# A change to a kernel

A Trainium2 kernel in raw Bass. Each change is traced through the code before it is run; then its result is given, and at the end why.

## The inputs

From the reference program:

~~~python
D_MODEL = 1024
BATCH = 1
SEQ = 256
DEPTH = 2
GRID_W = 64
CTX_LEN = 256
EPS = 1e-6
GLA_HEADS = 4
GLA_DV = D_MODEL // 2 // GLA_HEADS
GLA_DK = GLA_DV // 2
GLA_RANK = 16
GLA_NORMALIZER = 16.0
GLA_CHUNK = 64
CONV_CH = D_MODEL // 2
CONV_WIDTH = 31
ATT_HEAD_DIM = 128
ATT_HEADS = D_MODEL // ATT_HEAD_DIM
ATT_KV_HEADS = max(1, ATT_HEADS // 4)
ATT_BLOCK = 128
ROPE_THETA = 10000.0
MOE_GROUPS = 4
MOE_EXPERTS_PER_GROUP = 4
MOE_EXPERTS = MOE_GROUPS * MOE_EXPERTS_PER_GROUP
MOE_TOP_K = 2
MOE_HIDDEN = D_MODEL // 2
N_EVEN = (DEPTH + 1) // 2
N_ODD = DEPTH // 2
EVEN_SPLITS = [GLA_HEADS * GLA_DK, GLA_HEADS * GLA_DK, GLA_HEADS * GLA_DV, GLA_HEADS * GLA_DV,
               GLA_RANK, GLA_RANK, CONV_CH, CONV_CH]
EVEN_IN = int(sum(EVEN_SPLITS))
EVEN_MIX = GLA_HEADS * GLA_DV + CONV_CH
ODD_IN = (ATT_HEADS + 2 * ATT_KV_HEADS) * ATT_HEAD_DIM
ODD_MIX = ATT_HEADS * ATT_HEAD_DIM
kernel_name = "hybrid_gla_conv_gqa_hmoe_dit"
~~~

The reference program's inputs, by name, type and shape:

~~~text
x: float32 [1, 256, 1024]
c: float32 [1, 1024]
ctx: float32 [1, 256, 1024]
c_ctx: float32 [1024]
ada_w: float32 [2, 1024, 6144]
ada_b: float32 [2, 6144]
even_w_in: float32 [1, 1024, 2592]
even_dec_w_f: float32 [1, 16, 256]
even_dec_b_f: float32 [1, 256]
even_dec_w_b: float32 [1, 16, 256]
even_dec_b_b: float32 [1, 256]
even_gla_norm_g: float32 [1, 128]
even_conv_w: float32 [1, 31, 1, 512]
even_conv_b: float32 [1, 512]
even_conv_norm_g: float32 [1, 512]
even_conv_norm_b: float32 [1, 512]
even_w_out: float32 [1, 1024, 1024]
odd_w_in: float32 [1, 1024, 1536]
odd_q_norm_g: float32 [1, 128]
odd_k_norm_g: float32 [1, 128]
odd_w_out: float32 [1, 1024, 1024]
moe_w_group: float32 [2, 1024, 4]
moe_b_group: float32 [2, 4]
moe_w_router: float32 [2, 1024, 4, 4]
moe_b_router: float32 [2, 4, 4]
moe_w_gate: float32 [2, 16, 1024, 512]
moe_w_up: float32 [2, 16, 1024, 512]
moe_w_down: float32 [2, 16, 512, 1024]
final_norm_g: float32 [1024]
~~~

## The kernel

This version passes the check below. Parts that the changes do not touch are left out, as marked.

~~~python
from contextlib import ExitStack
import numpy as np
import concourse.bass as bass
from concourse import mybir
ALU = mybir.AluOpType
ACT = mybir.ActivationFunctionType
F32 = mybir.dt.float32
I32 = mybir.dt.int32
U32 = mybir.dt.uint32
AX_X = mybir.AxisListType.X
P = 128
D = 1024
KC = D // P
NT = 4
NLAT = 2
H_GLA, DK, DV = 4, 64, 128
CHUNK = 64
NCH = NT * P // CHUNK
RANK = 16
CONV_CH, TAPS = 512, 31
HALO = TAPS // 2
SEG = 256 + 2 * HALO
NPT = CONV_CH // P
HEADS, KV, HD = 8, 2, 128
NEXP, EPG = 16, 4
HID = 512
HC = HID // P
CAP = (128, 64)
MAXOV = 7
assert all(2 * n * P // cap - 1 == MAXOV for n, cap in zip((NT, NLAT), CAP))
NTL = NEXP + MAXOV + 1
EPS = 1e-6
SLOTS = 6
BW = KC * 512
GRID_W = 64
GATE_BANK = (6, 3)
ADA1 = (0, 1, 3, 4, 2, 5)
C_ID, C_LO, C_UP, C_ONE, C_TRI, C_COS, C_SIN = 0, 128, 256, 384, 512, 640, 768
C_EPS, C_W4, C_E, C_OVI, C_TOK, C_SEL = 896, 897, 901, 917, 933, 937
C_THR = 939
C_SUM = C_THR + 2 * MAXOV
C_END = C_SUM + NEXP + EPG
A_Q, A_K, A_V, A_R, A_U, A_MIX = 0, 1024, 2048, 4096, 6144, 6144 + NPT * 2 * SEG
A_END = A_MIX + 4096
M_H2, M_XG, M_XT, M_HID, M_HT, M_Y, M_SM = 0, 2048, 4096, 6144, 7168, 8192, 10240
O_Q, O_KV, O_QT, O_KT, O_P, O_PT, O_O = 0, 2048, 4096, 6144, 7168, 8192, 10240
def constant_table():
    t = np.zeros((P, C_END), np.float32)
    r = np.arange(P)
    same = (r[:, None] // CHUNK) == (r[None, :] // CHUNK)
    t[:, C_ID:C_ID + P] = np.eye(P)
    t[:, C_LO:C_LO + P] = same & (r[:, None] <= r[None, :])
    t[:, C_UP:C_UP + P] = same & (r[:, None] >= r[None, :])
    t[:, C_ONE:C_ONE + P] = 1.0
    t[:, C_TRI:C_TRI + P] = r[:, None] < r[None, :]
    for i in range(NEXP + EPG):
        t[i::32, C_SUM + i] = 1.0
    for r2 in range(2):
        t[r2::32, C_SEL + r2] = 1.0
    tok = np.arange(NLAT * P)
    pairs = HD // 4
    inv = (np.float32(10000.0) ** (-np.arange(pairs, dtype=np.float32) / np.float32(pairs))).astype(np.float32)
    ang = np.concatenate([(tok // GRID_W).astype(np.float32)[:, None] * inv,
                          (tok % GRID_W).astype(np.float32)[:, None] * inv], axis=-1)
    for j in range(NLAT):
        t[:, C_COS + 64 * j:C_COS + 64 * j + 64] = np.cos(ang[j * P:(j + 1) * P])
        t[:, C_SIN + 64 * j:C_SIN + 64 * j + 64] = np.sin(ang[j * P:(j + 1) * P])
    t[:, C_EPS] = EPS
    t[:, C_W4:C_W4 + 4] = [4, 3, 2, 1]
    t[:, C_E:C_E + NEXP] = np.arange(NEXP)
    t[:, C_OVI:C_OVI + 16] = np.arange(16)
    t[:, C_TOK:C_TOK + NT] = r[:, None] + P * np.arange(NT)[None, :]
    for l in range(2):
        t[:, C_THR + MAXOV * l:C_THR + MAXOV * (l + 1)] = CAP[l] * np.arange(1, MAXOV + 1)
    return t
def weight_stream():
    out = [("ada", 0, n) for n in range(4)] + [("ein", 0, "cg")] + [("ada", 0, n) for n in range(4, 12)]
    out += [("ein", 0, n) for n in ("ca", "qk", "v", "r")]
    out += [("ada", 1, 2 * s + h) for s in ADA1 for h in range(2)]
    out += [("eout", 0, 0), ("eout", 0, 1)]
    for l in range(2):
        out += [("g", l, 0), ("u", l, 0)]
        for e in range(1, NEXP):
            out += [("g", l, e), ("u", l, e), ("d", l, e - 1)]
        out += [("d", l, NEXP - 1)]
        if l == 0:
            out += [("oin", 0, 2), ("oin", 0, 0), ("oin", 0, 1), ("oout", 0, 0), ("oout", 0, 1)]
    return out
def hybrid_dit(nc, A, out):
    stream = weight_stream()
    at = {b: i for i, b in enumerate(stream)}
    ctx = ExitStack()
    with ctx:
        def sb(name, shape, dt=F32):
            return ctx.enter_context(nc.sbuf_tensor(name, shape, dt))
        sems = {}
        def sem(name):
            if name not in sems:
                sems[name] = ctx.enter_context(nc.semaphore(name))
            return sems[name]
        ring = sb("ring", [P, SLOTS, BW])
        x = sb("x", [P, NT, D])
        hT = sb("hT", [P, KC, 512])
        gb = sb("gb", [P, 4, D])
        mla = sb("mla", [P, 2048])
        ar = sb("ar", [P, A_END])
        cst = sb("cst", [P, C_END])
        modT = sb("modT", [P, 2, 4, KC, 2])
        cpar = sb("cpar", [P, NPT, 35])
        c_cols = sb("c_cols", [P, 2, KC])
        silu_c = sb("silu_c", [P, KC, 32])
        bias_cols = sb("bias_cols", [P, 2, 4, KC])
        ss = sb("ss", [P, 16])
        rstd = sb("rstd", [P, 16])
# ... lines 115 to 117 left out
        ps = ctx.enter_context(nc.psum_tensor("ps", [P, 8, 512], F32))
        h2_rows = nc.dram_tensor("h2_rows", (NT * P, D), F32, kind="Internal").ap()
        y_rows = nc.dram_tensor("y_rows", ((NEXP + MAXOV) * P, D), F32, kind="Internal").ap()
# ... lines 121 to 136 left out
        xn = view(A_R, 2, D)
        u_in = view(A_U, NPT, 2, SEG)
        mix = view(A_MIX, 8, 512)
        z_all = ar[0:33, A_MIX:A_MIX + 512]
# ... lines 141 to 160 left out
        def small(n):
            o = moff[0]
            moff[0] += n
            assert moff[0] <= A_END
            return ar[:, o:o + n]
        w_rt, r_bias = ar[:, M_XG:M_XG + KC * 32], ar[:, M_XG + KC * 32:M_XG + KC * 32 + 20]
        lg = small(NT * 20)
        R = {k: small(NT * n) for k, n in dict(
# ... lines 169 to 184 left out
        def arrived(eng, i):
            eng.wait_ge(sem(f"block_in{i % SLOTS}"), 16 * (i // SLOTS + 1))
        def blk(i):
            return ring[:, i % SLOTS, :].rearrange("p (c n) -> p c n", c=KC)
        UNITS = [(k, n) for k, c in (("cg", 4), ("ca", 4), ("qk", 4), ("z", 1), ("v", 4), ("r", 4)) for n in range(c)]
        OUNITS = [("kv", j) for j in range(NT)] + [(k, j) for k in ("q0", "q1") for j in range(NLAT)]
        N_SMALL = 10
        SEQ = ([4, 5, 6, 7, 0, 1, 2, 3], [7, 6, 5, 4, 3, 2, 1, 0])
        def taken_count(u):
            eng = "dve" if UNITS[u][0] == "ca" else "act"
            return eng, sum(1 for v in UNITS[:u + 1] if (v[0] == "ca") == (eng == "dve"))
        def wait_proj(eng, u):
            kind, n = UNITS[u]
            if n == 3:
                eng.wait_ge(sem("block_used"), at["ein", 0, kind] + 1)
            else:
                eng.wait_ge(sem("proj"), sum(1 for v in UNITS[:u + 1] if v[1] != 3))
        def oproj_last(u):
            return u + 1 == len(OUNITS) or OUNITS[u + 1][0] != OUNITS[u][0]
        def wait_oproj(eng, u):
            if oproj_last(u):
                eng.wait_ge(sem("block_used"), at["oin", 0, {"kv": 2, "q0": 0, "q1": 1}[OUNITS[u][0]]] + 1)
            else:
                eng.wait_ge(sem("oproj"), sum(1 for v in range(u + 1) if not oproj_last(v)))
# ... lines 209 to 224 left out
        OV_XT, OV_XGT, OV_GU, OV_SILU, OV_HID, OV_HT, OV_HIDT, OV_D, OV_Y = range(1, 10)
        OV_STEPS = OV_Y
        def xgt_copy(l, p, k):
            n = CAP[l]
            return (xgT[:, p, 4 * k:4 * k + 4, 0:n],
                    ps[:, 3 + k, 0:4 * n].rearrange("p (c n) -> p c n", c=4))
        def hid_width(l):
            return HID if l == 0 else HID // 2
        def y_copy(l, p, k):
            if l == 0:
                return yb[:, p, 512 * k:512 * k + 512], ps[:, 5 + k, :]
            return yb[64 * k:64 * k + 64, p, 0:512], ps[64 * k:64 * k + 64, 5 + k, :]
# ... lines 237 to 243 left out
        def y_free(eng, l, e, p):
            if not (isinstance(e, int) and e < 2 and l == 0):
                eng.wait_ge(sem(f"y_stored{p}"), (8 * e - 8 * p) if l == 0 else 128 + 16 * e - 16 * p)
        def gate_unit(l, s, r, h):
            return (4 * (s // 3) + 2 * r + h) if l == 0 else 8 + 2 * (s // 3) + h
        def gate_slot(l, s, r):
            return (2 * (s // 3) + r) if l == 0 else s // 3
        def xn_of(k):
            return view(O_O, 2, D) if k == 2 else xn
        NORM = {(0, 0): (0, NT), (0, 1): (1, NT), (1, 0): (2, NT), (1, 1): (3, NLAT)}
        MS = {0: 1, 1: 2, 2: 3, 3: 7}
        NBASE = {0: 0, 1: NT, 2: 2 * NT, 3: 3 * NT}
        @block.sync
        def _(sp):
            def src(b):
                kind, l, n = b
                if kind == "ada":
                    return A["ada_w"][l, :, n * 512:(n + 1) * 512].rearrange("(p c) n -> p c n", c=KC)
                if kind == "ein":
                    o = {"qk": 0, "v": 512, "r": 1024, "ca": 1568, "cg": 2080}[n]
                    return A["even_w_in"][0, :, o:o + 512].rearrange("(p c) n -> p c n", c=KC)
                if kind in ("eout", "oout"):
# ... lines 266 to 270 left out
            def expert_src(kind, l, e):
                if kind == "d":
                    return A["moe_w_down"][l, e, :, :].rearrange("(p c) n -> p (c n)", c=HC)
                return A["moe_w_gate" if kind == "g" else "moe_w_up"][l, e, :, :].rearrange(
                    "(p c) n -> p (c n)", c=KC)
# ... lines 276 to 320 left out
        def _(pe):
            def mm(o, l, r, start=True, stop=True):
                return nc.tensor.matmul(o, l, r, start=start, stop=stop)
            def ada_product(o, i):
                for c in range(KC):
                    g = c % 4
                    m = mm(o[32 * g:32 * g + 32, :], silu_c[:, c, :], blk(i)[:, c, :], c < 4, c >= 4)
                m.then_inc(sem("block_used"), 1)
            def gate_broadcast(l, s):
                b = GATE_BANK[l]
                for r in ((0, 1) if l == 0 else (0,)):
                    for h in range(2):
                        k = gate_unit(l, s, r, h)
                        if k >= 2:
                            pe.wait_ge(sem("gate_taken"), k - 1)
# ... lines 336 to 339 left out
                        m = mm(ps[:, b + h, :], cst[0:1, C_ONE:C_ONE + P],
                               bias_row[:, s // 3, h * 512:(h + 1) * 512], False, True)
                        m.then_inc(sem("gate_rows"), 1)
            def mod_columns(o, b):
                for c in range(KC):
                    m = mm(o[:, 2 * c:2 * c + 2], modrow[:, b, c::KC], cst[:, C_SEL:C_SEL + 2])
                m.then_inc(sem("mod_cols"), 1)
            def ada0(sections):
                for s in sections:
                    first = 0 if s < 2 else 4
                    for h in range(2):
                        n = 2 * s + h
                        i = at["ada", 0, n]
                        arrived(pe, i)
                        if n >= 2:
                            pe.wait_ge(sem("ada_added"), n - 1)
                        ada_product(ps[:, first + n % 2, :], i)
                    pe.wait_ge(sem("ada_added"), 2 * s + 2)
                    k = {0: 0, 1: 1, 2: 2, 3: 2, 4: 3, 5: 4}[s]
                    if k >= 1:
                        pe.wait_ge(sem("mod_taken"), k)
                    if s in (2, 5):
                        gate_broadcast(0, s)
                    else:
                        if s == 3:
                            pe.wait_ge(sem("gate_taken"), 4)
                        mod_columns(ps[:, 2 if s < 2 else 6, :], s % 2)
            def ada1(pair):
                for q in range(2):
                    for h in range(2):
                        m = 4 * pair + 2 * q + h
                        i = at["ada", 1, 2 * ADA1[2 * pair + q] + h]
                        arrived(pe, i)
                        if m >= 2:
                            pe.wait_ge(sem("ada_added"), 12 + m - 1)
                        if pair and m % 4 == 0:
                            pe.wait_ge(sem("mod_taken"), 4 + 2 * pair)
                        ada_product(ps[:, 4 + h, :], i)
                if pair < 2:
                    pe.wait_ge(sem("ada_added"), 12 + 4 * pair + 4)
                    for q in range(2):
                        mod_columns(ps[:, 4, 16 * q:16 * q + 16], q)
            def norm(l, w):
                k, n = NORM[l, w]
                for j in range(n):
                    q = NBASE[k] + j
                    pe.wait_ge(sem("xn_ready"), q + 1)
                    for h in range(2):
                        b = (2 * j + h) % 4
                        if q >= 2:
                            pe.wait_ge(sem("hT_act" if h == 0 else "hT_dve"), q - 1)
                        for cc in range(4):
                            m = nc.tensor.transpose(ps[:, b, cc * P:(cc + 1) * P], xn_of(k)[:, j % 2, 4 * h + cc::KC], ident)
                        m.then_inc(sem("xnT"), 1)
                pe.wait_ge(sem("hT_act"), NBASE[k] + n)
                pe.wait_ge(sem("hT_dve"), NBASE[k] + n)
            def even_in():
                for u, (kind, n) in enumerate(UNITS):
                    b = u % 4
                    if u >= 4:
                        eng, c = taken_count(u - 4)
                        pe.wait_ge(sem("proj_taken_" + eng), c)
                    if (kind, n) == ("ca", 0):
                        ada0(range(2, 6))
                        pe.wait_ge(sem("small_in"), 16 * N_SMALL)
                        for i in range(NPT):
                            m = mm(ps[:, 4, 64 * i:64 * i + 35], par_rows[:, i * P:(i + 1) * P], cst[0:35, C_ID:C_ID + 35])
                        m.then_inc(sem("par_ps"), 1)
                    if kind == "z":
                        pe.wait_ge(sem("small_in"), 16 * N_SMALL)
                        for c in range(KC):
                            m = mm(ps[0:32, b, :], w_z[:, c, :], hT[:, c, :], c == 0, c == KC - 1)
                        m.then_inc(sem("proj"), 1)
                        continue
                    i = at[("ein", 0, kind)]
                    if n == 0:
                        arrived(pe, i)
                    for c in range(KC):
                        if kind == "v":
                            m = mm(ps[:, b, :], hT[:, c, n * P:(n + 1) * P], blk(i)[:, c, :], c == 0, c == KC - 1)
                        else:
                            m = mm(ps[:, b, :], blk(i)[:, c, n * P:(n + 1) * P], hT[:, c, :], c == 0, c == KC - 1)
                    m.then_inc(sem("block_used" if n == 3 else "proj"), 1)
                    if (kind, n) == ("v", 3):
                        pe.wait_ge(sem("z_ready"), 2)
                        pe.wait_ge(sem("gate_taken"), 8)
                        for j in range(NT):
                            m = mm(ps[:, 4 + j, :], z_all[:, j * P:(j + 1) * P], dec_w)
                            m.then_inc(sem("gate_lin"), 1)
            def conv_norm():
                eng, c = taken_count(len(UNITS) - 1)
                pe.wait_ge(sem("proj_taken_" + eng), c)
                pe.wait_ge(sem("conv_done"), NPT * TAPS)
                for i in range(NPT):
                    m = mm(ps[:, 0, :], ones, mix[:, 4 + i, :], i == 0, i == NPT - 1)
                m.then_inc(sem("cn_sum"), 1)
                pe.wait_ge(sem("cn_sq"), NPT)
                for i in range(NPT):
                    m = mm(ps[:, 1, :], ones, sq4[:, i, :], i == 0, i == NPT - 1)
                m.then_inc(sem("cn_sum"), 1)
            def gla():
                pe.wait_ge(sem("la_ready"), NT)
                for pt in range(2):
                    for d in range(2):
                        for j in range(NT):
                            m = mm(ps[:, 4 + 2 * pt + d, j * P:(j + 1) * P],
                                   la[:, j, d * 256 + pt * P:d * 256 + pt * P + P],
                                   cst[:, (C_LO, C_UP)[d]:(C_LO, C_UP)[d] + P])
                        m.then_inc(sem("cum"), 1)
                pe.wait_ge(sem("cn_scaled"), NPT)
                for pt in range(2):
                    if pt:
                        pe.wait_ge(sem("o_taken"), 2)
                    for d in range(2):
                        pe.wait_ge(sem("ke_ready"), 2 * pt + d + 1)
                        for j in range(NT):
                            m = nc.tensor.transpose(ps[:, 2 + d, j * P:(j + 1) * P], k_e[:, d, j * P:(j + 1) * P], ident)
                        m.then_inc(sem("keT"), 1)
                    if pt:
                        pe.wait_ge(sem("att_masked"), 4)
                    for d in range(2):
                        pe.wait_ge(sem("ketok_ready"), 2 * pt + (1 if d == 0 else 2))
                        for n in range(NCH):
# ... lines 463 to 512 left out
            def even_out():
                pe.wait_ge(sem("conv_ready"), NPT)
                pe.wait_ge(sem("o_taken"), 4)
                i = at["eout", 0, 0]
# ... lines 517 to 532 left out
            def rows_and_router(l):
# ... lines 534 to 557 left out
                M = R["MM"]
# ... lines 559 to 570 left out
            def do_xt(l, p):
                n = CAP[l]
                for c in range(KC):
                    m = nc.tensor.transpose(ps[:, 3 + c // 4, (c % 4) * n:(c % 4 + 1) * n], xg[0:n, p, c * P:(c + 1) * P],
                                            ident[0:n, 0:n])
                return m
# ... lines 577 to 621 left out
            def hidden_t(l, e, p):
                pe.wait_ge(sem("hid_ready"), NEXP * l + e + 1)
                if not (isinstance(e, int) and e == 0 and l == 0):
                    pe.wait_ge(sem("hidT_ready"), NEXP * l + e)
                do_hidden_t(l, p).then_inc(sem("hidT_ps"), 1)
# ... lines 627 to 701 left out
                def score(u):
                    h, j = u // 2, u % 2
                    if u >= 3:
                        pe.wait_ge(sem("prob_exp"), u - 2)
                    mm(ps[:, u % 3, :], qhT[:, h, j * P:(j + 1) * P], khT[:, h // 4, :]).then_inc(sem("score_ps"), 1)
# ... lines 707 to 729 left out
                m.then_inc(sem("oh_ps"), 1)
            pe.wait_ge(sem("silu_ready"), 1)
            pe.wait_ge(sem("consts_in"), 16)
            ada0(range(2))
            pe.wait_ge(sem("mod_taken"), 2)
            norm(0, 0)
            even_in()
            conv_norm()
            gla()
            even_out()
            pe.wait_ge(sem("res_taken"), 2 * NT)
            norm(0, 1)
            rows_and_router(0)
            experts(0)
            overflow(0)
            gate_broadcast(1, 2)
            gate_broadcast(1, 5)
            pe.wait_ge(sem("gate_taken"), 12)
            pe.wait_ge(sem("combined"), NT)
            norm(1, 0)
            odd_mixer()
            pe.wait_ge(sem("oh_taken"), HEADS)
            out_proj(1, [at["oout", 0, 0], at["oout", 0, 1]], lambda c, j: ohT[:, c, j * P:(j + 1) * P], NLAT, 2 * NT)
            pe.wait_ge(sem("res_taken"), 2 * NT + 2 * NLAT)
            norm(1, 1)
            rows_and_router(1)
            experts(1)
            overflow(1)
        @block.scalar
        def _(act):
            chain = [0]
            def link(ins):
                chain[0] += 1
                ins.then_inc(sem("act_chain"), 1)
                act.wait_ge(sem("act_chain"), chain[0])
            A_ = nc.scalar.activation
            def gates(l):
                for s in (2, 5):
                    for r in ((0, 1) if l == 0 else (0,)):
                        for h in range(2):
                            act.wait_ge(sem("gate_rows"), gate_unit(l, s, r, h) + 1)
                            A_(gb[:, gate_slot(l, s, r), h * 512:(h + 1) * 512], ps[:, GATE_BANK[l] + h, :], ACT.Copy)\
                                .then_inc(sem("gate_taken"), 1)
            def ada1_rows(pair):
                for q in range(2):
                    for h in range(2):
                        act.wait_ge(sem("block_used"), at["ada", 1, 2 * ADA1[2 * pair + q] + h] + 1)
                        if pair == 0:
                            act.wait_ge(sem("cum"), 4)
                        else:
                            act.wait_ge(sem("mod_cols"), 4 + 2 * pair)
                        A_(modrow[:, q, h * 512:(h + 1) * 512], ps[:, 4 + h, :], ACT.Copy).then_inc(sem("ada_added"), 1)
            def squares(n, count, wait):
                for j in range(n):
                    wait(j)
                    if count + j >= 1:
                        act.wait_ge(sem("sq_done"), count + j)
                    A_(ps[:, 6:8, :].rearrange("p a b -> p (a b)"), x[:, j, :], ACT.Square, accum_out=ss[:, j:j + 1])\
                        .then_inc(sem("sq_done"), 1)
            def root(k):
                act.wait_ge(sem("ms_ready"), MS[k])
                A_(rstd[:, 0:NT], ss[:, 8:8 + NT], ACT.Sqrt).then_inc(sem("root_done"), 1)
            def norm(l, w, wait=lambda j: None):
                k, n = NORM[l, w]
                squares(n, NBASE[k], wait)
                root(k)
                if k == 0:
                    act.wait_ge(sem("mod_taken"), 2)
                for j in range(n):
                    q = NBASE[k] + j
                    act.wait_ge(sem("xnT"), 2 * q + 1)
                    for cc in range(4):
                        r = 0 if j < NLAT else 1
                        ins = A_(hT[:, cc, j * P:(j + 1) * P], ps[:, (2 * j) % 4, cc * P:(cc + 1) * P], ACT.Identity,
                                 bias=modT[:, l, 2 * w, cc, r:r + 1], scale=modT[:, l, 2 * w + 1, cc, r:r + 1])
                    ins.then_inc(sem("hT_act"), 1)
# ... lines 806 to 818 left out
            def router(l):
                act.wait_ge(sem("g_shift"), l + 1)
                A_(R["gx"][:, 0:4 * NORM[l, 1][1]], R["ge"][:, 0:4 * NORM[l, 1][1]], ACT.Exp).then_inc(sem("g_exp"), 1)
                act.wait_ge(sem("e_shift"), l + 1)
                A_(R["ex"][:, 0:NORM[l, 1][1]], R["dd"][:, 0:NORM[l, 1][1]], ACT.Exp).then_inc(sem("e_exp"), 1)
            def xgt_half(l, e, p):
                act.wait_ge(sem("xgT_ps"), NEXP * l + e + 1)
                wait_expert(act, "u", l, e - 2)
                A_(*xgt_copy(l, p, 0), ACT.Copy).then_inc(sem("xgT_act"), 1)
            def silu(l, e, p):
                wait_expert(act, "g", l, e)
                if not (isinstance(e, int) and e < 2 and l == 0):
                    act.wait_ge(sem("hidT_ps"), NEXP * l + e - 1)
                A_(hid[:, p, 0:hid_width(l)], ps[:, 0, 0:hid_width(l)], ACT.Silu).then_inc(sem("silu_done"), 1)
            def y_half(l, e, p):
                wait_expert(act, "d", l, e)
                y_free(act, l, e, p)
                A_(*y_copy(l, p, 0), ACT.Copy).then_inc(sem("y_act"), 1)
                act.wait_ge(sem("y_act"), NEXP * l + e + 1)
                act.wait_ge(sem("y_dve"), NEXP * l + e + 1)
                store_y(l, e, p, sem(f"y_stored{p}"))
            def experts(l):
                xgt_half(l, 0, 0)
                silu(l, 0, 0)
                xgt_half(l, 1, 1)
                def step(e, p, last=False):
                    silu(l, e, p)
                    if not last:
                        xgt_half(l, e + 1, 1 - p)
                    y_half(l, e - 1, 1 - p)
                step(1, 1)
                with act.Fori(0, NEXP // 2 - 2) as t:
                    step(2 * t + 2, 0)
                    step(2 * t + 3, 1)
                step(NEXP - 2, 0)
                step(NEXP - 1, 1, last=True)
                y_half(l, NEXP - 1, 1)
            def overflow(l):
                n = act.value_load(ov_n, min_val=0, max_val=MAXOV)
                for p in range(2):
                    act.wait_ge(sem(f"y_stored{p}"), 128 if l == 0 else 128 + 256)
                with act.If(n > 0):
                    with act.Fori(0, n) as t:
                        act.wait_ge(sem(f"ov_step{l}"), OV_STEPS * t + OV_GU)
                        A_(hid[:, 0, 0:hid_width(l)], ps[:, 0, 0:hid_width(l)], ACT.Silu).then_inc(sem(f"ov_step{l}"), 1)
                        act.wait_ge(sem(f"ov_step{l}"), OV_STEPS * t + OV_Y)
                        store_y(l, t + NEXP, 0, sem(f"ov_stored{l}"))
                        act.wait_ge(sem(f"ov_stored{l}"), 16 * (l + 1) * t + 16 * (l + 1))
                act.sem_inc(sem("y_complete"), 1)
            def even_in():
                for u, (kind, n) in enumerate(UNITS):
                    if kind == "ca":
                        if n == 0:
                            gates(0)
                        continue
                    wait_proj(act, u)
                    b = ps[:, u % 4, :]
                    if kind == "cg":
                        ins = A_(mix[:, 4 + n, :], b, ACT.Sigmoid)
                    elif kind == "qk":
                        ins = A_((qT if n < 2 else kT)[:, n % 2, :], b, ACT.Copy, scale=float(DK) ** -0.5 if n < 2 else 1.0)
                    elif kind == "z":
                        ins = A_(z_all[0:32, :], ps[0:32, u % 4, :], ACT.Copy)
                    elif kind == "v":
                        ins = A_(v_tok[:, n, :], b, ACT.Copy)
                    else:
                        ins = A_(rT[:, n, :], b, ACT.Silu)
                    ins.then_inc(sem("proj_taken_act"), 1)
                    if kind == "z":
                        act.wait_ge(sem("proj_taken_act"), taken_count(u)[1])
                        act.sem_inc(sem("z_ready"), 1)
                    if (kind, n) == ("v", 3):
                        for j in range(NT):
                            act.wait_ge(sem("gate_lin"), j + 1)
                            A_(la[:, j, :], ps[:, 4 + j, :], ACT.Abs).then_inc(sem("la_act"), 1)
                        for k, (f, s, bias) in enumerate(((ACT.Exp, -1.0, 0.0), (ACT.Ln, 1.0, 1.0))):
                            for j in range(NT):
                                act.wait_ge(sem("la_act"), NT * k + j + 1)
                                A_(la[:, j, :], la[:, j, :], f, scale=s, bias=cst[:, C_ONE:C_ONE + 1] if bias else 0.0)\
                                    .then_inc(sem("la_act"), 1)
            def conv_norm():
                for i in range(NPT):
                    act.wait_ge(sem("cn_centred"), i + 1)
                    A_(sq4[:, i, :], mix[:, 4 + i, :], ACT.Square).then_inc(sem("cn_sq"), 1)
                act.wait_ge(sem("cn_sum"), 2)
                A_(ps[:, 2, :], ps[:, 1, :], ACT.Sqrt, scale=1.0 / CONV_CH, bias=eps).then_inc(sem("cn_root"), 1)
                for i in range(NPT):
                    act.wait_ge(sem("cn_scaled"), i + 1)
                    A_(mix[:, 4 + i, :], mix[:, 4 + i, :], ACT.Silu, scale=cpar[:, i, 32:33], bias=cpar[:, i, 33:34])\
                        .then_inc(sem("conv_ready"), 1)
            def gla():
# ... lines 910 to 996 left out
            def head_out(h):
                act.wait_ge(sem("oh_ps"), h + 1)
                A_(ohT[:, h, :], ps[:, 5 + h % 2, 0:256], ACT.Copy).then_inc(sem("oh_taken"), 1)
# ... lines 1000 to 1013 left out
            overflow(0)
            gates(1)
            norm(1, 0, lambda j: act.wait_ge(sem("combined"), j + 1))
            odd_mixer()
# ... lines 1018 to 1029 left out
        def _(dve):
            chain = [0]
            def link(ins):
                chain[0] += 1
                ins.then_inc(sem("dve_chain"), 1)
                dve.wait_ge(sem("dve_chain"), chain[0])
            V = nc.vector
            def mod_column(l, k, cols):
                V.scalar_tensor_tensor(modT[:, l, k, :, :], cols.rearrange("p (c r) -> p c r", r=2),
                                       float(k % 2), bias_cols[:, l, k, :].unsqueeze(2).to_broadcast([P, KC, 2]),
                                       ALU.add, ALU.add).then_inc(sem("mod_taken"), 1)
            def ada0(sections):
                for s in sections:
                    first = 0 if s < 2 else 4
                    for h in range(2):
                        n = 2 * s + h
                        dve.wait_ge(sem("block_used"), at["ada", 0, n] + 1)
                        if s >= 2:
                            if s - 2 in (2, 5):
                                dve.wait_ge(sem("gate_rows"), gate_unit(0, s - 2, 1, 1) + 1)
                            else:
                                dve.wait_ge(sem("mod_cols"), {0: 0, 1: 1, 3: 2, 4: 3}[s - 2] + 1)
                        V.tensor_copy(modrow[:, s % 2, h * 512:(h + 1) * 512], ps[:, first + n % 2, :]).then_inc(sem("ada_added"), 1)
                    if s not in (2, 5):
                        k = {0: 0, 1: 1, 3: 2, 4: 3}[s]
                        dve.wait_ge(sem("mod_cols"), k + 1)
                        if k == 0:
                            dve.wait_ge(sem("bias_cols0_in"), 32)
                        elif k == 2:
                            dve.wait_ge(sem("bias_cols_in"), 16 * 6)
                        mod_column(0, k, ps[:, 2 if s < 2 else 6, 0:16])
            def ada1_columns(pair):
                dve.wait_ge(sem("mod_cols"), 4 + 2 * pair + 2)
                for q in range(2):
                    mod_column(1, 2 * pair + q, ps[:, 4, 16 * q:16 * q + 16])
            def mean_square(n, width, count):
                V.tensor_scalar(ss[:, 8:8 + n], ss[:, 0:n], 1.0 / width, EPS, ALU.mult, ALU.add)\
                    .then_inc(sem("ms_ready"), 1)
                dve.wait_ge(sem("root_done"), count)
                link(V.reciprocal(rstd[:, 0:n], rstd[:, 0:n]))
            def norm(l, w):
                k, n = NORM[l, w]
                dve.wait_ge(sem("sq_done"), NBASE[k] + n)
                mean_square(n, D, MS[k])
                def half(j):
                    q = NBASE[k] + j
                    r = 0 if j < NLAT else 1
                    dve.wait_ge(sem("xnT"), 2 * q + 2)
                    for cc in range(4):
                        ins = V.tensor_scalar(hT[:, 4 + cc, j * P:(j + 1) * P], ps[:, (2 * j + 1) % 4, cc * P:(cc + 1) * P],
                                              modT[:, l, 2 * w + 1, 4 + cc, r:r + 1], modT[:, l, 2 * w, 4 + cc, r:r + 1],
                                              ALU.mult, ALU.add)
                    ins.then_inc(sem("hT_dve"), 1)
                for j in range(n):
                    if j >= 2:
                        dve.wait_ge(sem("xnT"), 2 * (NBASE[k] + j) - 2)
                    V.tensor_scalar(xn_of(k)[:, j % 2, :], x[:, j, :], rstd[:, j:j + 1], None, ALU.mult)\
                        .then_inc(sem("xn_ready"), 1)
                    if j:
                        half(j - 1)
                half(n - 1)
# ... lines 1091 to 1093 left out
                def r(name):
                    return R[name][:, 0:n]
                def r4(name):
                    return R[name][:, 0:4 * n].rearrange("p (j k) -> p j k", k=4)
                def r16(name):
                    return R[name][:, 0:16 * n].rearrange("p (j k) -> p j k", k=16)
                def b4(name):
                    return R[name][:, 0:n].unsqueeze(2).to_broadcast([P, n, 4])
                def first_one(dst, name):
                    w4 = cst[:, C_W4:C_W4 + 4].unsqueeze(1).to_broadcast([P, n, 4])
                    link(V.tensor_tensor(r4("sc"), r4(name), w4, ALU.mult))
                    link(V.tensor_reduce(r("mx"), r4("sc"), AX_X, ALU.max))
                    link(V.tensor_tensor(r4(dst), r4("sc"), b4("mx"), ALU.is_equal))
# ... lines 1107 to 1129 left out
                def r12(name):
                    return R[name][:, 0:2 * n].rearrange("p (k j) -> p k j", k=2)
                def r32(name):
                    return R[name].rearrange("p (k j e) -> p k j e", k=2, e=16)[:, :, 0:n, :]
                def over_experts(ap):
                    return ap.unsqueeze(1).unsqueeze(1).to_broadcast([P, 2, n, 16])
# ... lines 1136 to 1174 left out
                link(V.scalar_tensor_tensor(r12("py"), r12("tile"), float(cap), r12("sl"), ALU.mult, ALU.add))
                V.tensor_copy(posy.rearrange("p (k j) -> p k j", k=2)[:, :, 0:n], r12("py")).then_inc(sem("positions"), 1)
# ... lines 1177 to 1200 left out
            def xgt_half(l, e, p):
                dve.wait_ge(sem("xgT_ps"), NEXP * l + e + 1)
                wait_expert(dve, "u", l, e - 2)
                V.tensor_copy(*xgt_copy(l, p, 1)).then_inc(sem("xgT_dve"), 1)
            def hidden(l, e, p):
                dve.wait_ge(sem("silu_done"), NEXP * l + e + 1)
                wait_expert(dve, "u", l, e)
                hw = hid_width(l)
                V.tensor_tensor(hid[:, p, 0:hw], hid[:, p, 0:hw], ps[:, 1, 0:hw], ALU.mult).then_inc(sem("hid_ready"), 1)
            def hidden_t(l, e, p):
                dve.wait_ge(sem("hidT_ps"), NEXP * l + e + 1)
                wait_expert(dve, "d", l, e - 2)
                hw = hid_width(l)
                V.tensor_copy(hidT[:, p, :, :].rearrange("p a b -> p (a b)")[:, 0:hw], ps[:, 2, 0:hw])\
                    .then_inc(sem("hidT_ready"), 1)
            def y_half(l, e, p):
                wait_expert(dve, "d", l, e)
                y_free(dve, l, e, p)
                V.tensor_copy(*y_copy(l, p, 1)).then_inc(sem("y_dve"), 1)
# ... lines 1220 to 1223 left out
                def step(e, p, last=False):
                    hidden_t(l, e - 1, 1 - p)
                    hidden(l, e, p)
                    if not last:
                        xgt_half(l, e + 1, 1 - p)
                    y_half(l, e - 1, 1 - p)
# ... lines 1230 to 1251 left out
                        V.tensor_copy(*y_copy(l, 0, 0))
                        V.tensor_copy(*y_copy(l, 0, 1))\
                            .then_inc(sem(f"ov_step{l}"), 1)
            def combine(l):
                for j in range(NORM[l, 1][1]):
                    b = j % 2
                    dve.wait_ge(sem(f"yg_in{b}"), 32 * (2 * l + j // 2 + 1))
                    slot = (2 + (0 if j < NLAT else 1)) if l == 0 else 1
                    link(V.tensor_scalar(yg[:, b, 0, :], yg[:, b, 0, :], w1[:, j:j + 1], None, ALU.mult))
                    link(V.scalar_tensor_tensor(yg[:, b, 0, :], yg[:, b, 1, :], w2[:, j:j + 1], yg[:, b, 0, :],
                                                ALU.mult, ALU.add))
                    link(V.tensor_tensor(yg[:, b, 0, :], yg[:, b, 0, :], gb[:, slot, :], ALU.mult))
                    V.tensor_tensor(x[:, j, :], x[:, j, :], yg[:, b, 0, :], ALU.add).then_inc(sem("combined"), 1)
                dve.wait_ge(sem("combined"), NT if l == 0 else NT + NLAT)
            def residual(l, n_tiles, base):
                for h in range(2):
                    for j in range(n_tiles):
                        u = n_tiles * h + j
                        slot = (0 if j < NLAT else 1) if l == 0 else 0
                        wait_res(dve, l, u)
                        V.tensor_tensor(res[:, u % 2, :], ps[:, u % 4, :], gb[:, slot, h * 512:(h + 1) * 512], ALU.mult)\
                            .then_inc(sem("res_taken"), 1)
                        dve.wait_ge(sem("res_taken"), base + u + 1)
                        V.tensor_tensor(x[:, j, h * 512:(h + 1) * 512], x[:, j, h * 512:(h + 1) * 512], res[:, u % 2, :],
                                        ALU.add).then_inc(sem("x_added"), 1)
                dve.wait_ge(sem("x_added"), base + 2 * n_tiles)
            def conv():
                for n in range(NPT):
                    u = UNITS.index(("ca", n))
                    wait_proj(dve, u)
                    dve.wait_ge(sem("proj_taken_act"), n + 1)
                    if n == 0:
                        dve.wait_ge(sem("margins"), 1)
                    V.tensor_tensor(u_in[:, n, :, HALO:HALO + 256], ps[:, u % 4, :].rearrange("p (s t) -> p s t", s=2),
                                    mix[:, 4 + n, :].rearrange("p (s t) -> p s t", s=2), ALU.mult)\
                        .then_inc(sem("proj_taken_dve"), 1)
                dve.wait_ge(sem("proj_taken_dve"), NPT)
                acc = [mix[:, 4 + n, :].rearrange("p (s t) -> p s t", s=2) for n in range(NPT)]
                for n in range(NPT):
                    V.tensor_scalar(acc[n], u_in[:, n, :, 0:256], cpar[:, n, 0:1], cpar[:, n, 31:32], ALU.mult, ALU.add)\
                        .then_inc(sem("conv_done"), 1)
                with dve.Fori(1, TAPS) as t:
                    for n in range(NPT):
                        dve.wait_ge(sem("conv_done"), NPT * t + (n - 3))
                        V.scalar_tensor_tensor(acc[n], u_in[:, n, :, bass.ds(t, 256)], cpar[:, n, bass.ds(t, 1)], acc[n],
                                               ALU.mult, ALU.add).then_inc(sem("conv_done"), 1)
            def gate_logs():
                for j in range(NT):
                    dve.wait_ge(sem("la_act"), 2 * NT + j + 1)
                    V.scalar_tensor_tensor(la[:, j, :], ps[:, 4 + j, :], 0.0, la[:, j, :], ALU.min, ALU.subtract)\
                        .then_inc(sem("la_ready"), 1)
            def conv_norm():
                dve.wait_ge(sem("cn_sum"), 1)
                for i in range(NPT):
                    V.scalar_tensor_tensor(mix[:, 4 + i, :], ps[:, 0, :], -1.0 / CONV_CH, mix[:, 4 + i, :],
                                           ALU.mult, ALU.add).then_inc(sem("cn_centred"), 1)
                dve.wait_ge(sem("cn_root"), 1)
                link(V.reciprocal(ps[:, 2, :], ps[:, 2, :]))
                dve.wait_ge(sem("cn_sq"), NPT)
                for i in range(NPT):
                    V.tensor_tensor(mix[:, 4 + i, :], mix[:, 4 + i, :], ps[:, 2, :], ALU.mult).then_inc(sem("cn_scaled"), 1)
            def gla():
                wait_proj(dve, len(UNITS) - 1)
                for pt in range(2):
                    for d in range(2):
                        dve.wait_ge(sem("last_ready"), 2 * pt + d + 1)
                        dve.wait_ge(sem("qk_exp"), 4 * pt + 2 * d + 2)
                        if pt:
                            dve.wait_ge(sem("o_sum"), 2)
                        V.tensor_tensor(k_e[:, d, :].rearrange("p (n t) -> p n t", t=CHUNK),
                                        lastS[:, d, :].unsqueeze(2).to_broadcast([P, NCH, CHUNK]),
                                        ps[:, 4 + 2 * pt + d, :].rearrange("p (n t) -> p n t", t=CHUNK), ALU.subtract)\
                            .then_inc(sem("ke_diff"), 1)
# ... lines 1325 to 1361 left out
                for h in range(4):
# ... lines 1363 to 1365 left out
                    link(V.tensor_tensor(mix[:, h, :], mix[:, h, :], rs, ALU.mult))
                    V.scalar_tensor_tensor(mix[:, h, :], rT[:, h, :], cpar[:, 0, 34:35], mix[:, h, :], ALU.mult, ALU.mult)\
                        .then_inc(sem("mix_ready"), 1)
            def rotate(t, j, nh):
# ... lines 1370 to 1385 left out
                rb = rstd[:, 0:n].rearrange("p (j h) -> p j h", j=nj).unsqueeze(3).to_broadcast([P, nj, nh, HD])
                link(V.tensor_tensor(t4, t4, rb, ALU.mult))
                for j in range(nj):
                    link(V.tensor_tensor(t4[:, j], t4[:, j], g.unsqueeze(1).to_broadcast([P, nh, HD]), ALU.mult))
            def odd_mixer():
                dve.wait_ge(sem("norm_g_in"), 48)
                dve.wait_ge(sem("k_sq"), 1)
                heads_norm(kv_tok[:, :, 0:256].rearrange("p j (h k) -> p j h k", h=KV), gb[:, 3, P:2 * P], NT, KV, 4)
                for j in range(NLAT):
                    ins = rotate(kv_tok[:, j, 0:256], j, KV)
                    if j == 0:
                        link(ins)
                ins.then_inc(sem("k_rot"), 1)
                for half in range(2):
                    dve.wait_ge(sem("q_sq"), half + 1)
                    qh = q_tok[:, :, 512 * half:512 * half + 512]
                    heads_norm(qh.rearrange("p j (h k) -> p j h k", h=4), gb[:, 3, 0:P], NLAT, 4, 5 + half)
                    for j in range(NLAT):
                        ins = rotate(qh[:, j, :], j, 4)
                    ins.then_inc(sem("q_rot"), 1)
                scale = float(HD) ** -0.5
                for u in range(2 * HEADS + 1):
                    if u < 2 * HEADS:
                        dve.wait_ge(sem("score_ps"), u + 1)
                        link(V.tensor_reduce(ss[:, 4 + u % 4:5 + u % 4], ps[:, u % 3, :], AX_X, ALU.max))
                        V.tensor_scalar(ss[:, u % 4:u % 4 + 1], ss[:, 4 + u % 4:5 + u % 4], -scale, None, ALU.mult)\
                            .then_inc(sem("neg_max"), 1)
                    if 1 <= u <= 2 * HEADS:
                        v = u - 1
                        dve.wait_ge(sem("prob_exp"), v + 1)
                        link(V.reciprocal(rstd[:, 4 + v % 4:5 + v % 4], rstd[:, v % 4:v % 4 + 1]))
                        V.tensor_scalar(prob[:, v % 2, :], prob[:, v % 2, :], rstd[:, 4 + v % 4:5 + v % 4], None, ALU.mult)\
                            .then_inc(sem("prob_ready"), 1)
            V.memset(silu_c[:, :, :], 0.0).then_inc(sem("silu_zero"), 1)
            ada0(range(2))
            norm(0, 0)
            ada0(range(2, 6))
            dve.wait_ge(sem("par_ps"), 1)
            link(V.tensor_copy(cpar[:, :, :], ps[:, 4, 0:64 * NPT].rearrange("p (i k) -> p i k", k=64)[:, :, 0:35]))
            conv()
            gate_logs()
            conv_norm()
            gla()
            residual(0, NT, 0)
            norm(0, 1)
            router(0)
            experts(0)
            overflow(0)
            combine(0)
            norm(1, 0)
            odd_mixer()
            residual(1, NLAT, 2 * NT)
            norm(1, 1)
            router(1)
            experts(1)
            overflow(1)
            combine(1)
            dve.wait_ge(sem("sq_done"), NBASE[3] + 2 * NLAT)
            mean_square(NLAT, D, 8)
            for j in range(NLAT):
                V.scalar_tensor_tensor(x[:, j, :], x[:, j, :], rstd[:, j:j + 1], gb[:, 2, :], ALU.mult, ALU.mult)\
                    .then_inc(sem("final_ready"), 1)
        @block.gpsimd
        def _(pool):
            chain = [0]
            def link(ins):
                chain[0] += 1
                ins.then_inc(sem("pool_chain"), 1)
                pool.wait_ge(sem("pool_chain"), chain[0])
            G = nc.gpsimd
            def gate_bias(l):
                for k, t in enumerate((2, 5)):
                    pool.dma_start(bias_row[:, k, :], A["ada_b"][l:l + 1, t * D:(t + 1) * D]).then_inc(sem("gate_bias_in"), 16)
            def router_params(l):
                wv = w_rt.rearrange("p (c k) -> p c k", k=32)
# ... lines 1461 to 1468 left out
            def dispatch(l):
                pool.wait_ge(sem("idx_ready"), l + 1)
                for p in range(2):
                    pool.wait_ge(sem(f"h2_stored{p}"), 8 * (NT if l == 0 else NT + NLAT))
# ... lines 1473 to 1487 left out
                    pool.wait_ge(sem("xgT_ps"), NEXP * (l + 1))
                    with pool.Fori(0, n) as t:
                        G.tensor_copy(idxc[:, 0:1], idx[:, bass.ds(t + NEXP, 1)]).then_inc(sem(f"ov_col{l}"), 1)
                        pool.wait_ge(sem(f"ov_col{l}"), t + 1)
                        pool.sem_inc(sem("waits_passed"), 1)
                        G.indirect_dma_start(xg[0:CAP[l], 0, :], None, h2_rows,
                                             bass.IndirectOffsetOnAxis(ap=idxc[0:CAP[l], 0:1], axis=0)).then_inc(sem(f"ov_xg{l}"), 16)
                        pool.wait_ge(sem(f"ov_step{l}"), OV_STEPS * t + OV_Y)
            def combine(l):
                pool.wait_ge(sem("y_complete"), l + 1)
                pool.wait_ge(sem("positions"), l + 1)
                for j in range(NORM[l, 1][1]):
                    if j >= 2:
                        pool.wait_ge(sem("combined"), j - 1)
                    for k in range(2):
                        G.indirect_dma_start(yg[:, j % 2, k, :], None, y_rows,
                                             bass.IndirectOffsetOnAxis(ap=posy[:, 4 * k + j:4 * k + j + 1], axis=0))\
                            .then_inc(sem(f"yg_in{j % 2}"), 16)
            for l in range(2):
                for k, t in enumerate((0, 1, 3, 4)):
                    pool.dma_start(bias_cols[:, l, k, :], A["ada_b"][l, t * D:(t + 1) * D].rearrange("(p c) -> p c", c=KC))\
                        .then_inc(sem("bias_cols0_in" if (l, k) in ((0, 0), (0, 1)) else "bias_cols_in"), 16)
            gate_bias(0)
            link(G.memset(par_rows, 0.0))
            link(G.memset(dec_w, 0.0))
            link(G.memset(z_all[32:33, :], 1.0))
            pool.sem_inc(sem("z_ready"), 1)
            G.memset(u_in[:, :, :, :].rearrange("p a b c -> p (a b c)"), 0.0).then_inc(sem("u_zero"), 1)
            small = [(par_rows[0:31, :], A["even_conv_w"].rearrange("a w b n -> (a w b) n")),
                     (par_rows[31:32, :], A["even_conv_b"]), (par_rows[32:33, :], A["even_conv_norm_g"]),
                     (par_rows[33:34, :], A["even_conv_norm_b"]), (par_rows[34:35, 0:P], A["even_gla_norm_g"]),
                     (w_z, A["even_w_in"][0, :, 1536:1568].rearrange("(p c) n -> p c n", c=KC)),
                     (dec_w[0:16, 0:256], A["even_dec_w_f"][0]), (dec_w[16:32, 256:512], A["even_dec_w_b"][0]),
                     (dec_w[32:33, 0:256], A["even_dec_b_f"]), (dec_w[32:33, 256:512], A["even_dec_b_b"])]
            for dst, src in small:
                pool.dma_start(dst, src).then_inc(sem("small_in"), 16)
            pool.wait_ge(sem("gate_rows"), 8)
            pool.wait_ge(sem("u_zero"), 1)
            for t in range(MAXOV):
                pool.dma_start(y_rows[(NEXP + t) * P:(NEXP + t + 1) * P, :], ar[:, A_U:A_U + D]).then_inc(sem("y_zero"), 16)
            pool.wait_ge(sem("y_zero"), 16 * MAXOV)
            pool.sem_inc(sem("margins"), 1)
            pool.wait_ge(sem("o_sum"), 4)
            router_params(0)
            dispatch(0)
            def gathers(l):
                gather(l, 0, 0)
                gather(l, 1, 1)
                with pool.Fori(0, NEXP // 2 - 1) as t:
                    gather(l, 2 * t + 2, 0)
                    gather(l, 2 * t + 3, 1)
            gathers(0)
            overflow(0)
            pool.wait_ge(sem("xgT_ps"), NEXP)
            gate_bias(1)
            combine(0)
            pool.wait_ge(sem("combined"), NT)
            for dst, src in ((gb[:, 2, :], A["final_norm_g"].rearrange("(a n) -> a n", a=1).to_broadcast([P, D])),
                             (gb[:, 3, 0:P], A["odd_q_norm_g"].to_broadcast([P, P])),
                             (gb[:, 3, P:2 * P], A["odd_k_norm_g"].to_broadcast([P, P]))):
                pool.dma_start(dst, src).then_inc(sem("norm_g_in"), 16)
            pool.wait_ge(sem("oh_taken"), HEADS)
            router_params(1)
            dispatch(1)
            gathers(1)
            overflow(1)
            combine(1)
_INS = ["x", "c", "ctx", "c_ctx", "ada_w", "ada_b", "even_w_in", "even_dec_w_f", "even_dec_b_f", "even_dec_w_b",
        "even_dec_b_b", "even_gla_norm_g", "even_conv_w", "even_conv_b", "even_conv_norm_g", "even_conv_norm_b",
        "even_w_out", "odd_w_in", "odd_q_norm_g", "odd_k_norm_g", "odd_w_out", "moe_w_group", "moe_b_group",
        "moe_w_router", "moe_b_router", "moe_w_gate", "moe_w_up", "moe_w_down", "final_norm_g"]
def kernel(**inputs):
    import concourse.bacc as bacc
# ... lines 1561 to 1564 left out
    for name, a in named:
        arrays[f"in_{name}"] = a
        handles[name] = nc.dram_tensor(f"in_{name}", a.shape, mybir.dt.from_np(a.dtype), kind="ExternalInput").ap()
    out = nc.dram_tensor("out_0", (1, 256, D), F32, kind="ExternalOutput").ap()
# ... lines 1569 to 1572 left out
~~~

## The check

Each version is built for the chip and then run in the instruction-level simulator with its race detector on. The run must end, and the outputs must be finite and agree with the reference within bounds. A version can fail by a data race, a semaphore race, a deadlock, NaN or inf, wrong values, a read of memory that it has not written, or a refusal by the build. The simulator fills memory that was never written with NaN and refuses most reads of bytes that still belong to an earlier tile. The race detector takes semaphore waits and drains, with what follows from them, as order. Queue order serves between TensorE's matmuls and transposes, except in the row-tile case below; on another engine it does not order a compute instruction's write after an earlier compute instruction's read, whatever the distance. It also counts as data races, when nothing orders them, two engines on one PSUM bank and 32-partition quadrant, reads included; two matmuls from different row tiles of one tiling mode into one bank and quadrant; and two Pool instructions in which different Q7 cores both read or both write the same 16 partitions, the cores being counted from each operand's start partition. A wait on an engine's compute instruction covers its earlier compute instructions. Most reads of SBUF or PSUM bytes last written under another tensor's name are refused, padding included.

## Change 1, to the kernel above

~~~diff
--- before.py
+++ after.py
@@ -74,8 +74,8 @@
         t[:, C_THR + MAXOV * l:C_THR + MAXOV * (l + 1)] = CAP[l] * np.arange(1, MAXOV + 1)
     return t
 def weight_stream():
-    out = [("ada", 0, n) for n in range(4)] + [("ein", 0, "cg")] + [("ada", 0, n) for n in range(4, 12)]
-    out += [("ein", 0, n) for n in ("ca", "qk", "v", "r")]
+    out = [("ada", 0, n) for n in range(4)] + [("ein", 0, "cg")] + [("ada", 0, n) for n in range(4, 6)]
+    out += [("ein", 0, "ca")] + [("ada", 0, n) for n in range(6, 12)] + [("ein", 0, n) for n in ("qk", "v", "r")]
     out += [("ada", 1, 2 * s + h) for s in ADA1 for h in range(2)]
     out += [("eout", 0, 0), ("eout", 0, 1)]
     for l in range(2):
@@ -400,7 +400,9 @@
                         eng, c = taken_count(u - 4)
                         pe.wait_ge(sem("proj_taken_" + eng), c)
                     if (kind, n) == ("ca", 0):
-                        ada0(range(2, 6))
+                        ada0(range(2, 3))
+                    if (kind, n) == ("qk", 0):
+                        ada0(range(3, 6))
                         pe.wait_ge(sem("small_in"), 16 * N_SMALL)
                         for i in range(NPT):
                             m = mm(ps[:, 4, 64 * i:64 * i + 35], par_rows[:, i * P:(i + 1) * P], cst[0:35, C_ID:C_ID + 35])
@@ -423,6 +425,7 @@
                     if (kind, n) == ("v", 3):
                         pe.wait_ge(sem("z_ready"), 2)
                         pe.wait_ge(sem("gate_taken"), 8)
+                        pe.wait_ge(sem("conv_done"), 1)
                         for j in range(NT):
                             m = mm(ps[:, 4 + j, :], z_all[:, j * P:(j + 1) * P], dec_w)
                             m.then_inc(sem("gate_lin"), 1)
@@ -763,8 +766,8 @@
                 ins.then_inc(sem("act_chain"), 1)
                 act.wait_ge(sem("act_chain"), chain[0])
             A_ = nc.scalar.activation
-            def gates(l):
-                for s in (2, 5):
+            def gates(l, sections=(2, 5)):
+                for s in sections:
                     for r in ((0, 1) if l == 0 else (0,)):
                         for h in range(2):
                             act.wait_ge(sem("gate_rows"), gate_unit(l, s, r, h) + 1)
@@ -869,7 +872,9 @@
                 for u, (kind, n) in enumerate(UNITS):
                     if kind == "ca":
                         if n == 0:
-                            gates(0)
+                            gates(0, (2,))
+                        if n == 3:
+                            gates(0, (5,))
                         continue
                     wait_proj(act, u)
                     b = ps[:, u % 4, :]
@@ -1285,6 +1290,9 @@
                     V.tensor_tensor(u_in[:, n, :, HALO:HALO + 256], ps[:, u % 4, :].rearrange("p (s t) -> p s t", s=2),
                                     mix[:, 4 + n, :].rearrange("p (s t) -> p s t", s=2), ALU.mult)\
                         .then_inc(sem("proj_taken_dve"), 1)
+                ada0(range(3, 6))
+                dve.wait_ge(sem("par_ps"), 1)
+                link(V.tensor_copy(cpar[:, :, :], ps[:, 4, 0:64 * NPT].rearrange("p (i k) -> p i k", k=64)[:, :, 0:35]))
                 dve.wait_ge(sem("proj_taken_dve"), NPT)
                 acc = [mix[:, 4 + n, :].rearrange("p (s t) -> p s t", s=2) for n in range(NPT)]
                 for n in range(NPT):
@@ -1419,9 +1427,7 @@
             V.memset(silu_c[:, :, :], 0.0).then_inc(sem("silu_zero"), 1)
             ada0(range(2))
             norm(0, 0)
-            ada0(range(2, 6))
-            dve.wait_ge(sem("par_ps"), 1)
-            link(V.tensor_copy(cpar[:, :, :], ps[:, 4, 0:64 * NPT].rearrange("p (i k) -> p i k", k=64)[:, :, 0:35]))
+            ada0(range(2, 3))
             conv()
             gate_logs()
             conv_norm()
@@ -1521,7 +1527,7 @@
                      (dec_w[32:33, 0:256], A["even_dec_b_f"]), (dec_w[32:33, 256:512], A["even_dec_b_b"])]
             for dst, src in small:
                 pool.dma_start(dst, src).then_inc(sem("small_in"), 16)
-            pool.wait_ge(sem("gate_rows"), 8)
+            pool.wait_ge(sem("gate_rows"), 1)
             pool.wait_ge(sem("u_zero"), 1)
             for t in range(MAXOV):
                 pool.dma_start(y_rows[(NEXP + t) * P:(NEXP + t + 1) * P, :], ar[:, A_U:A_U + D]).then_inc(sem("y_zero"), 16)
~~~

### Trace

**Step 1. Hunks.**
- `weight_stream`: block "ca" moves ahead of ada 6..11, so indices 7..13 are permuted. Ring slots and `at` are touched.
- PE `even_in`: section 2 stays at ("ca",0). Sections 3..5 and the `par_rows` product move to ("qk",0). Banks 4..7 and `par_ps` are touched.
- PE at ("v",3): a new wait, `conv_done` 1, before banks 4..7 are written.
- ACT `gates` gains a `sections` argument. Section 2 is taken at ca0 and section 5 at ca3.
- DVE `conv`: `ada0(range(3, 6))`, the `par_ps` wait and the `cpar` copy come after the four `u_in` products. The main sequence keeps only section 2.
- Pool: the `gate_rows` wait before the y_rows zeroing drops from 8 to 1.

**Step 2. Does the stream match PE's order?** The new indices are ada0..3 = 0..3, cg = 4, ada4,5 = 5,6, ca = 7, ada6..11 = 8..13, qk = 14, v = 15, r = 16. PE uses cg, ada4, ada5, ca0..3, ada6..11, qk, z, v, r. `block_used` rises once per `ada_product` and once at each `n == 3`, so ca3 makes it 8 = at(ca)+1, ada6 makes it 9, ada11 makes it 14 and qk3 makes it 15. The waits use `at[...] + 1`, so they agree. From qk on the indices are as before. The load loop is in left-out lines; `arrived` uses i % 6 and i // 6, which follow the list.

**Step 3. Can the engines block each other?** Followed by value:
- PE u=4: waits `proj_taken_act` 1, then runs section 2 (n=4,5) with `ada_added` 3 and 4, then 6. DVE supplies these in `ada0(range(2, 3))`, where s-2=0 needs `mod_cols` 1. Then come gate units 0..3; units 2 and 3 wait for `gate_taken` 1 and 2, from ACT at ca0.
- Pool passes `gate_rows` 1, stores seven zero tiles and raises `margins`.
- PE runs ca0..3 into banks 0..3, waiting for `proj_taken_act` 1..4. These come from cg, which ACT finished before `gates`.
- DVE products need the projections, `proj_taken_act` n+1 and `margins`; nothing later from PE.
- PE u=8 waits for `proj_taken_dve` 1, then runs ada6.. . DVE reaches s=3 after ca3, which PE has already issued.
- ACT at u=7 waits for `gate_rows` 5..8. PE unit 6 waits for `gate_taken` 5, given after unit 4, and unit 7 for 6.

PE then waits for `small_in`, whose DMAs Pool issued before its `gate_rows` wait. DVE waits for `par_ps` and continues. The chain has no cycle.

**Step 4. Does the new `conv_done` wait close a cycle?** DVE gives the first increment after `cpar` and `proj_taken_dve` 4. Neither needs a v product or `gate_lin`. `gate_logs`, which does need them, follows `conv`. All `conv_done` increments are DVE's, and value 1 cannot be reached before the first `V.tensor_scalar(acc[n], ...)`. That closes it.

**Step 5. Banks 4 and 5.** ada6 writes bank 4 after `ada_added` 5, the copy of ada4. ada7 writes bank 5 after 6, and so on; ada11 waits for 10. The `par_rows` product writes bank 4 after the section-5 wait `ada_added` 12, so the copy of ada10 is over. Could `gate_lin` j=0 overwrite bank 4 while DVE still copies `cpar`? Previously the copy preceded every ca product and that chain ordered it; now it follows them. `pe.wait_ge(sem("conv_done"), 1)` stands before the matmul, and the increment is issued after `link(V.tensor_copy(cpar...))`, which itself waits for completion. Closed.

**Step 6. Banks 6 and 7.** Section 3 waits for `gate_taken` 4, so ACT has left both banks, then writes 16 columns of bank 6. Section 4 waits for `mod_taken` 3. Section 5 waits for `mod_taken` 4 before unit 4 overwrites bank 6. Unit 5 in bank 7 waits for `gate_taken` 4. `gate_lin` waits for `gate_taken` 8. At any moment DVE and ACT stand on different banks here: DVE reads bank 6 for mod columns only after gate unit 3 is taken.

**Step 7. Banks 0..3.** ca u=4..7 are read by DVE. qk u=8..11 write them after `proj_taken_dve` 1..4 respectively, by `taken_count(u - 4)`. z at u=12 waits for the ACT count. The moved ada work does not touch these banks.

**Step 8. `modrow`.** Slot 0 holds section 2; section 4 rewrites it after `gate_rows` 4 (`gate_unit(0,2,1,1)+1` = 4). Slot 1 holds section 1; section 3 waits for `mod_cols` 2; section 5 waits for `mod_cols` 3. The placements of `modrow`, `la` and `par_rows` are left out. If `la` shares bytes with `modrow`, ACT's first `la` write waits for `gate_lin`, which PE issues after all section-5 reads, so completion covers them. `par_rows` is read before the qk0 product, so before any new `qT` write.

**Step 9. `cpar` and `modT`.** First reads of `cpar` are the `V.tensor_scalar(acc[n], ...)` right after the linked copy, with ACT and later DVE readers downstream. Columns k=2,3 of `modT` are written in `conv`, long before `norm(0, 1)`, whose `xnT` follows DVE work after them. `bias_cols_in` 96 is six DMAs issued early by Pool.

**Step 10. The Pool wait.** Does DVE now write `u_in` under a y_rows DMA? `margins` is raised only after `y_zero` 16·7, and DVE waits for it at n=0. The zeros are guarded by `u_zero`. Did 8 protect `bias_row`? `gate_bias(1)` follows `xgT_ps` 16, which PE issues after both broadcasts, so no ordering is lost.

**Step 11. ACT neighbours.** `gates(1)` keeps the default sections. `gates(0, (5,))` writes `gb` slots 2 and 3; section 2 writes 0 and 1. `gate_taken` still totals 8, then 12. The counts in `UNITS` are unchanged, and `proj_taken_act` remains ACT's own.

**Step 12. `ada_added` sharing.** DVE gives 1..12 and ACT gives 13 onward, after `cum` 4. That needs `la_ready`, issued by DVE after `conv`, so the order between the two sources stays.

**Step 13. Weighing.** No fault was found. The riskiest new access is `gate_lin` over the bank from which `cpar` is copied; the `conv_done` wait closes it. The remaining doubt is the unseen load loop and the unseen aliases in `ar` and `mla`. The forecast is that the version will pass.

Verdict before the run: it passes the check (chance of passing: 88 in 100).

### Result

The version passed the check.

## Why change 1 passed

A near version failed with a data race:

~~~text
PsumBankConflict: PSUM bank conflict (core 0): PE WRITE(ps) and the earlier DVE READ(ps) both use PSUM bank 4, partitions 0-31, and nothing orders them: the earlier instruction is DVE instruction #44 and engine PE is only synchronized with DVE instructions through #43.
Prior Instruction I-3743 : DVE TensorCopy wait:S[par_ps]>=1 out=[dt.float32@cpar_set:[[140, 128], [1, 140]]] in=[dt.float32@ps_set+2048:[[4096, 128], [64, 4], [1, 35]]]  update:S[dve_chain]++1
[cut]
~~~

From that version to this one:

~~~diff
--- before.py
+++ after.py
@@ -426,4 +426,5 @@
                         pe.wait_ge(sem("z_ready"), 2)
                         pe.wait_ge(sem("gate_taken"), 8)
+                        pe.wait_ge(sem("conv_done"), 1)
                         for j in range(NT):
                             m = mm(ps[:, 4 + j, :], z_all[:, j * P:(j + 1) * P], dec_w)
~~~

The risk is bank 4. The change moves DVE's `link(V.tensor_copy(cpar[:, :, :], ps[:, 4, ...` behind the four `u_in` products, so PE's waits on `proj_taken_dve` no longer cover it. In the kernel before the change the copy came first, and the `proj_taken_dve` wait ahead of qk 0 covered it.

PE's next writes to bank 4 are the `gate_lin` products. Without the added line their nearest waits are `z_ready` and `gate_taken` 8, from Pool and ACT, which say nothing of the copy. PE's newest knowledge of DVE is then `ada_added` 12.

Counting DVE instructions in the printed code: 1 memset, 6 for sections 0 and 1, 22 in `norm`, 2 for section 2, 4 products, 8 for sections 3 to 5. That makes 43, and the copy is the 44th, as the message says: "only synchronized with DVE instructions through #43". The PE write is not named; it is likely `gate_lin` with j = 0.

`pe.wait_ge(sem("conv_done"), 1)` closes it: DVE issues its first `conv_done` increment only after `link` has waited for the copy. The deciding rule is in the PSUM skill page and the message: two engines on one bank and quadrant must be ordered, by a semaphore that covers the read. No chip was run.

The trace in hindsight. One detail of step 3 is false: it says that DVE supplies `ada_added` 3, 4 and 6 in `ada0(range(2, 3))`, but 3 and 4 come from section 1 in `ada0(range(2))`, and section 2 gives 5 and 6; the conclusion that there is no cycle stands. Step 5 decided the case: it asked whether `gate_lin` j=0 could overwrite bank 4 during the `cpar` copy and closed this with the added wait; step 4 showed that the wait makes no cycle. The near version's message confirms that the risk is real, and the pass of this version, one line apart, shows that this line removes it. Steps 2 and 8 lean on left-out lines: the load loop, and the placement of `modrow`, `la` and `par_rows`. The pass leaves no failure on the simulated run for those doubts, though the lines stay unseen.

To carry over. When a PSUM read is moved behind instructions whose increments used to cover it, find the next access to that bank and quadrant by another engine, reads included, and check that what that engine has waited for covers the moved read.
